# A change to a kernel

A Trainium2 kernel in Tile. Each change is traced through the code before it is run; then its result is given, and at the end why.

## The inputs

From the reference program:

~~~python
D_MODEL = 2048
BATCH = 1
SEQ = 256
DEPTH = 2
GRID_W = 64
CTX_LEN = 256
N_MIXERS = 3
EXPAND = 2
D_BRANCH = EXPAND * D_MODEL
FNET_GROUPS = 16
FNET_GROUP_DIM = D_BRANCH // FNET_GROUPS
ATTN_HEAD_DIM = 64
ATTN_Q_HEADS = D_BRANCH // ATTN_HEAD_DIM
ATTN_KV_HEADS = 8
ATTN_GROUP = ATTN_Q_HEADS // ATTN_KV_HEADS
WINDOW = 128
ATTN_BLOCK = 128
ROPE_BASE = 10000.0
GMLP_CHUNK = 128
GMLP_GROUPS = 16
GMLP_GROUP_DIM = D_BRANCH // GMLP_GROUPS
EPS = 1e-6
NEG_INF = -1e30
kernel_name = 'hybrid_fnet_swa_gmlp_prefix_dit'
_drawn_inputs = setup_inputs
def setup_inputs(seed: int = 0) -> dict:
    key = jax.random.key(seed)
    ks = jax.random.split(key, 18)
    n_of = [len(range(m, DEPTH, N_MIXERS)) for m in range(N_MIXERS)]
    kvw2 = 2 * ATTN_KV_HEADS * ATTN_HEAD_DIM
    def nrm(k, shape, s):
        return jax.random.normal(k, shape, jnp.float32) * s
    return {
        'x': nrm(ks[0], (BATCH, SEQ, D_MODEL), 1.0),
        'c': nrm(ks[1], (BATCH, D_MODEL), 1.0),
        'ctx': nrm(ks[2], (BATCH, CTX_LEN, D_MODEL), 1.0),
        'c_ctx': nrm(ks[3], (D_MODEL,), 1.0),
        'norm_g': 1.0 + nrm(ks[4], (DEPTH, D_MODEL), 0.02),
        'ada_w': nrm(ks[5], (DEPTH, D_MODEL, 3 * D_MODEL), 0.5 * D_MODEL ** -0.5),
        'ada_b': nrm(ks[6], (DEPTH, 3 * D_MODEL), 0.02),
        'w_out': nrm(ks[7], (DEPTH, D_BRANCH, D_MODEL), D_BRANCH ** -0.5),
        'fnet_w_in': nrm(ks[8], (n_of[0], D_MODEL, 2 * D_BRANCH), D_MODEL ** -0.5),
        'fnet_w_mix': nrm(ks[9], (n_of[0], FNET_GROUPS, FNET_GROUP_DIM, FNET_GROUP_DIM), FNET_GROUP_DIM ** -0.5),
        'attn_w_in': nrm(ks[10], (n_of[1], D_MODEL, 2 * D_BRANCH + kvw2), D_MODEL ** -0.5),
        'attn_sink': nrm(ks[11], (n_of[1], ATTN_Q_HEADS), 0.5),
        'gmlp_w_in': nrm(ks[12], (n_of[2], D_MODEL, 3 * D_BRANCH), D_MODEL ** -0.5),
        'gmlp_w_s': nrm(ks[13], (n_of[2], GMLP_GROUPS, GMLP_CHUNK, GMLP_CHUNK), GMLP_CHUNK ** -0.5),
        'gmlp_b_s': 1.0 + nrm(ks[14], (n_of[2], GMLP_GROUPS, GMLP_CHUNK), 0.02),
        'gmlp_ln_g': 1.0 + nrm(ks[15], (n_of[2], D_BRANCH), 0.02),
        'gmlp_ln_b': nrm(ks[16], (n_of[2], D_BRANCH), 0.02),
        'final_g': 1.0 + nrm(ks[17], (D_MODEL,), 0.02),
    }
def setup_inputs(seed=0):
    import zlib
    import numpy as np
    out = dict(_drawn_inputs(seed))
    spreads = {}
    factors = {'ctx': 4.084, 'norm_g': 8.0, 'ada_b': 4.499, 'attn_sink': 8.0, 'final_g': 2.823}
    for name, (base, spread) in spreads.items():
        noise = np.random.default_rng([zlib.crc32(name.encode()), seed]).standard_normal(out[name].shape)
        drawn = base * np.exp(spread * noise) if base else spread * noise
        out[name] = __import__('jax').numpy.asarray(drawn.astype(out[name].dtype))
    for name, factor in factors.items():
        out[name] = (out[name] * factor).astype(out[name].dtype)
    return out
~~~

## The kernel

This version passes the check below. Parts that the changes do not touch are left out, as marked.

~~~python
from contextlib import ExitStack, nullcontext
import numpy as np
import concourse.bass as bass
import concourse.tile as tile
from concourse import mybir
from concourse._compat import with_exitstack
from concourse.masks import make_identity
F32 = mybir.dt.float32
F32R = mybir.dt.float32r
AF = mybir.ActivationFunctionType
ALU = mybir.AluOpType
AX = mybir.AxisListType
P = 128
D = 2048
KT = D // P
DB = 4096
NB = DB // P
N = 256
G = 16
GD = 256
NE = 6
EPS = 1e-6
@with_exitstack
def tile_dit(ctx: ExitStack, tc: tile.TileContext, a: dict, out: bass.AP):
    nc = tc.nc
    V, S, PE, GP = nc.vector, nc.scalar, nc.tensor, nc.gpsimd
    const = ctx.enter_context(tc.tile_pool(name="const", bufs=1))
    rawp = ctx.enter_context(tc.tile_pool(name="raw", bufs=3))
    wsp = ctx.enter_context(tc.tile_pool(name="ws", bufs=6))
    actp = ctx.enter_context(tc.tile_pool(name="act", bufs=20))
    pp = ctx.enter_context(tc.tile_pool(name="ps", bufs=8, space=bass.MemoryType.PSUM))
    dram = ctx.enter_context(tc.tile_pool(name="dram", bufs=1, space=bass.MemoryType.DRAM))
    def psum():
        return pp.tile([P, 512], F32, tag="ps", name="ps")
    def raw(src, q=None):
        t = rawp.tile([P, D], F32, tag="raw", name="raw")
        n = src.shape[-1]
        last_dma[0] = (q or nc.sync).dma_start(t[:, :n], src).ins
        return t
    last_dma = [None]
    def act(dt=F32):
        return actp.tile([P, 512], dt, tag="act", name="act")
    def cload(name, shape, q=None, pool=const):
        t = pool.tile(shape, F32, tag=name, name=name)
        (q or nc.gpsimd).dma_start(t, a[name])
        return t
    def split(h, l, src):
        S.copy(h, src)
        V.tensor_tensor(l, src, h.bitcast(F32), op=ALU.subtract)
    def ws(name, dt=F32):
        return wsp.tile([P, 1024], dt, tag="ws", name=name)
    def half_split(t, i):
        h, l = ws("wh", F32R), ws("wl", F32R)
        cast[0] = S.copy(h, t[:, i * 1024 : (i + 1) * 1024]).ins
        V.tensor_tensor(l, t[:, i * 1024 : (i + 1) * 1024], h.bitcast(F32), op=ALU.subtract)
        return h, l
    cast = [None]
    def ws_split(t):
        return [half_split(t, i) for i in range(2)]
    def mm3(o, wh, wl, xh, xl, start, stop):
        PE.matmul(o, wh, xh, start=start, stop=False)
        PE.matmul(o, wh, xl, start=False, stop=False)
        return PE.matmul(o, wl, xh, start=False, stop=stop).ins
    epsd = const.tile([P, 1], F32, name="epsd")
    GP.memset(epsd, EPS)
    def root(r, v, t, src, bias=None, between=lambda: None):
        first = S.activation(t, src, AF.Sqrt, bias=epsd if bias is None else bias, scale=1.0 / D).ins
        vi = V.tensor_scalar(v, src, 1.0 / D, EPS if bias is None else bias, op0=ALU.mult, op1=ALU.add).ins
        with tc.issue_after(vi):
            between()
        V.reciprocal(r, t)
        V.tensor_tensor(t, r, r, op=ALU.mult)
        V.scalar_tensor_tensor(t, t, -0.5, v, op0=ALU.mult, op1=ALU.mult)
        return first, V.scalar_tensor_tensor(r, t, 1.5, r, op0=ALU.add, op1=ALU.mult).ins
    ident = const.tile([P, P], F32, name="ident")
    make_identity(nc, ident)
    ones = const.tile([P, 1], F32, name="ones")
    GP.memset(ones, 1.0)
    mhalf = const.tile([P, 4], F32, name="mhalf")
    GP.memset(mhalf, -0.5)
    def bcast_rows(r4, dst):
        o = psum()
        for t in range(4):
            PE.matmul(o[:, t * P : (t + 1) * P], r4[:, t : t + 1].broadcast_to([P, P]), ident, start=True, stop=True)
        S.copy(dst, o)
    gs0 = const.tile([P, KT, 2], F32, name="gs0")
    sh0 = const.tile([P, KT, 2], F32, name="sh0")
    gt0 = const.tile([P, KT, 2], F32, name="gt0")
    gs1 = const.tile([P, KT, 2], F32, name="gs1")
    sh1 = const.tile([P, KT, 2], F32, name="sh1")
    gt1 = const.tile([P, KT, 1], F32, name="gt1")
# ... lines 92 to 95 left out
    root_set = const.tile([P, 1], F32, name="root_set")
    S.activation(root_set, epsd, AF.Sqrt)
    sel = const.tile([P, 2], F32, name="sel")
    V.tensor_reduce(sel, ident.rearrange("p (c s) -> p s c", s=32)[:, 0:2, :], axis=AX.X, op=ALU.add)
    def load_uh(g, kh, ld=raw):
        v = ld(a["wu"][g, kh])[:, : 8 * 2 * 127].rearrange("p (k s c) -> p k s c", k=8, s=2)
        m = wsp.tile([P, 8, 127], F32, tag="ws", name="wm")
        V.tensor_tensor(m, v[:, :, 0, :], v[:, :, 1, :], op=ALU.subtract)
        V.tensor_tensor(v[:, :, 0, :], v[:, :, 0, :], v[:, :, 1, :], op=ALU.add)
        return v[:, :, 0, :], m
    def wf(name, dt=F32):
        return wfp.tile([P, 1024], dt, tag="wf", name=name)
    def split_uh(v, m, nms=("m", "p")):
        fl = {}
        for nm, t in [(nm, {"m": m, "p": v}[nm]) for nm in nms]:
            l, h = (wf(f"w{nm}{x}", F32R)[:, : 8 * 127].rearrange("p (k c) -> p k c", k=8) for x in "lh")
            split(h, l, t)
            fl[nm] = (h, l)
        return fl
    def raw_u(src):
        ucnt[0] += 1
        if ucnt[0] % 4:
            return raw(src)
        t = rawu.tile([P, D], F32, tag="rawu", name="rawu")
        nc.sync.dma_start(t[:, : src.shape[-1]], src)
        return t
    ucnt = [0]
    def load_u(g):
        return [split_uh(*f) for f in [load_uh(g, kh, raw_u) for kh in range(2)]]
    lay0 = ctx.enter_context(ExitStack())
    adap = lay0.enter_context(tc.tile_pool(name="ada", bufs=1))
    hxp = lay0.enter_context(tc.tile_pool(name="hx", bufs=14))
    c32 = adap.tile([P, KT, 32], F32, name="c32")
# ... lines 129 to 131 left out
    def hxt(dt=F32):
        return hxp.tile([P, 512], dt, tag="hx", name="hx")
    def h_tile(k):
        return hxt(F32R) if k in outer else act(F32R)
    r_bc = adap.tile([P, 512], F32, name="r_bc")
# ... lines 137 to 140 left out
    sx = sta.enter_context(tc.tile_pool(name="sx", reuse_waits="tile", bufs=1))
    zd = [dram.tile([P, 512], F32, name=f"zd{b}") for b in range(NE)]
    wu0 = []
    with tc.tile_pool(name="st", reuse_waits="tile", bufs=1, side="right") as st, ExitStack() as sts:
        dm = sx.tile([P, 2, N], F32, name="dm")
        ss = st.tile([P, 4, 4], F32, name="ss")
        rr = st.tile([P, 4], F32, name="rr")
        f0 = st.tile([P, KT, 2], F32, name="f0")
        sh16 = st.tile([P, KT, 2], F32, name="sh16")
# ... lines 150 to 152 left out
        def raw_st(src):
            n = ring[0] % ring[1]
            ring[0] += 1
            if n < 3:
                t = rawp.tile([P, D], F32, tag="raw", name="raw")
            elif n < 5:
                t = st.tile([P, D], F32, tag="raw2", name="raw2", bufs=2)
            else:
                t = r3[0].tile([P, D], F32, tag="raw3", name="raw3")
            load(t[:, : src.shape[-1]], src)
            return t
        def load(dst, src):
            with tc.issue_after(last_dma[0]) if last_dma[0] else nullcontext():
                last_dma[0] = nc.sync.dma_start(dst, src).ins
        extp = []
        def ext(dt=F32):
            return extp[0].tile([P, 512], dt, tag="ext", name="ext")
# ... lines 170 to 174 left out
        def ada_load(n):
            i, which, kg = strips[n]
            adat[n] = raw_st(a["awp"][which, i, kg])
        for t in range(4):
            xn.append(sx.tile([P, D], F32, tag="xn", name="xn", bufs=4))
# ... lines 180 to 186 left out
        def pinned():
            return tc.issue_after(pe_end[0]) if pe_end[0] else nullcontext()
        def square(t, n=2, b=0):
            w = 2048 // n
            for c, f in enumerate((S, V)):
                dump = wsp.tile([P, 1024], F32, tag="ws", name="dump")[:, 0:w]
                x = xn[t][:, (b + c) * w : (b + c + 1) * w]
                o = ss[:, t, b + c : b + c + 1]
                if f is S:
                    S.activation(dump, x, AF.Square, accum_out=o)
                else:
                    V.tensor_tensor_reduce(dump, x, x, 1.0, 0.0, ALU.mult, ALU.add, o)
        def norm(s, between=lambda: None, under=lambda: None):
            q = slice(2 * s, 2 * s + 2)
            s2 = st.tile([P, 2], F32, name=f"s2{s}")
            with tc.issue_after(rend[0]) if s else nullcontext():
                V.tensor_reduce(s2, ss[:, q, 0 : 2 if s else 4], axis=AX.X, op=ALU.add)
            v, r, t = (st.tile([P, 2], F32, name=f"r{n}{s}") for n in "vrt")
            chain = root(r, v, t, s2, None, between)[1]
            dh = sx.tile([P, 2, N], F32R, name=f"dh{s}")
            dl = sx.tile([P, 2, N], F32R, name=f"dl{s}")
# ... lines 208 to 217 left out
        def xsplit(t, c):
            h, l = (sx.tile([P, 512], F32R, tag=f"xs{j}", name=f"xs{j}", bufs=4) for j in range(2))
            split(h, l, xn[t][:, c * 512 : (c + 1) * 512])
            xs[t, c] = (h, l)
        def dft(s, c):
            xv = [xs.pop((2 * s + tt, c)) for tt in range(2)]
            dh, dl = dd[s]
            for kp in (2 * c, 2 * c + 1):
                o = psum()
                for kk in range(2):
                    for tt in range(2):
                        q = slice((kp % 2) * N + kk * P, (kp % 2) * N + (kk + 1) * P)
                        pe_end[0] = mm3(o[:, kk * N : (kk + 1) * N], xv[tt][0][:, q], xv[tt][1][:, q], dh[:, tt, :], dl[:, tt, :], tt == 0, tt == 1)
                rawx[kp][s] = act()
                S.copy(rawx[kp][s], o)
        xT = [[None, None] for _ in range(8)]
        def turn_x(s, kps):
            o = {kp: psum() for kp in kps}
            for tt in range(2):
                for kp in kps:
                    for kk in range(2):
                        pe_end[0] = PE.transpose(o[kp][:, kk * N + tt * P : kk * N + (tt + 1) * P], xn[2 * s + tt][:, (2 * kp + kk) * P : (2 * kp + kk + 1) * P], ident).ins
            return o
        def copy_x(s, kp, o):
            xT[kp][s] = hxt() if kp < 4 else act()
            if kp % 2:
                S.copy(xT[kp][s], o)
            else:
                V.tensor_copy(xT[kp][s], o)
        def x_load(kp):
            t = xT[kp][1] = hxt()
            load(t.rearrange("p (k n) -> p k n", k=2), a["xT"][:, 2 * kp : 2 * kp + 2, N : 2 * N])
# ... lines 250 to 264 left out
        def rows_of(which):
            r = st.tile([P, 512], F32, tag="rows", name="rows")
            S.copy(r, oa.pop(which))
            return r
        def turn():
# ... lines 270 to 276 left out
            mod = st.tile([P, 4, 2], F32, tag="mod", name="mod")
# ... lines 278 to 284 left out
        def z_load(i):
            if i:
                t = [wf("wr"), wf("wr"), (ws if i == 2 else wf)("wr")]
            else:
                t = [sx.tile([P, D], F32, tag="xn", name="xn", bufs=4) for _ in range(2)]
                t = [t[0][:, 0:1024], t[0][:, 1024:2048], t[1][:, 0:1024]]
            for j in range(2):
                load(t[j], a["wz0"][i, :, j * 1024 : (j + 1) * 1024])
            load(t[2].rearrange("p (b c) -> p b c", b=NE - 4), a["wz"][0 : NE - 4, :, i * 512 : (i + 1) * 512].rearrange("b p c -> p b c"))
            return t
        def z_split(i, t):
            h, l = ((wf if i % 2 else ws)(n, F32R) for n in ("wh", "wl"))
            split(h, l, t)
            return h, l
        def z_w(i, t, half):
            p = z_split(i, t[half])
            if half == 0:
                q = z_split(i, t[2])
                zb[i] = [tuple(x[:, b * 512 : (b + 1) * 512] for x in q) for b in range(NE - 4)]
            for j in (2 * half, 2 * half + 1):
                zw[4 * i + j] = [
                    *(tuple(t[:, (j % 2) * 512 + b * P : (j % 2) * 512 + (b + 1) * P] for t in p) for b in range(4)),
                    *(tuple(t[:, j * P : (j + 1) * P] for t in q) for q in zb[i]),
                ]
# ... lines 309 to 311 left out
        def z_x(k):
            h, l = (ext(F32R), ext(F32R)) if k else (hxt(F32R), hxt(F32R))
            for s in range(2):
                q = slice(s * N, (s + 1) * N)
                t = xT[k // 2][s][:, (k % 2) * N : (k % 2 + 1) * N]
                V.scalar_tensor_tensor(t, t, gs0[:, k, s : s + 1], r_bc[:, q], op0=ALU.mult, op1=ALU.mult)
                S.activation(h[:, q], t, AF.Identity, bias=sh0[:, k, s : s + 1])
                z_l[k] = V.scalar_tensor_tensor(l[:, q], t, sh0[:, k, s : s + 1], h[:, q].bitcast(F32), op0=ALU.add, op1=ALU.subtract).ins
            zx[k] = (h, l)
        def z_step(k, bs=range(NE)):
            if not zo:
                zo.extend(psum() for _ in range(NE))
            with pinned():
                for b in bs:
                    pe_end[0] = mm3(zo[b], *zw[k][b], *zx[k], k == 0, k == KT - 1)
            if NE - 1 in bs:
                zx.pop(k)
# ... lines 329 to 408 left out
        wfp = us.enter_context(tc.tile_pool(name="wfp", reuse_waits="tile", bufs=8))
        extp.append(sts.enter_context(tc.tile_pool(name="extp", reuse_waits="tile", bufs=10, side="right")))
        r3.append(sts.enter_context(tc.tile_pool(name="raw3", reuse_waits="tile", bufs=1, side="right")))
        ub = us.enter_context(tc.tile_pool(name="ub", reuse_waits="tile", bufs=1))
        ch = ub.tile([P, 4, P], F32R, name="ch")
        cl = ub.tile([P, 4, P], F32R, name="cl")
        ring[:] = 0, 6
        for i in range(4):
            for j in range(4):
# ... lines 418 to 436 left out
                if i == 2 and j == 2:
                    cst = wsp.tile([P, 4, P], F32, tag="ws", name="cst")
# ... lines 439 to 450 left out
    uc = us.enter_context(tc.tile_pool(name="uc", reuse_waits="tile", bufs=2, side="right"))
    mk = cload("mk", [96, G], pool=adap)
    wsr = wsp.tile([P, 512], F32, tag="ws", name="wsr")
# ... lines 454 to 459 left out
    ua = us.enter_context(tc.tile_pool(name="ua", reuse_waits="tile", bufs=2))
    def load_m(g):
        m = uc.tile([P, 2, GD], F32, tag="m", name="m", bufs=1) if g else wsp.tile([P, 2, GD], F32, tag="ws", name="m")
        (nc.scalar if g else nc.gpsimd).dma_start(m, a["wm"][g])
        mt = wsp.tile([P, 2, GD], F32, tag="ws", name="mt")
        lr = uc.tile([P, 2, GD], F32R, tag="ml", name="ml")
        mh = uc.tile([P, 2, GD], F32R, tag="mh", name="mh")
# ... lines 467 to 477 left out
        pqh = ua.tile([P, 512], F32R, tag="pqh", name="pqh")
        pql = ua.tile([P, 512], F32R, tag="pql", name="pql")
        split(pqh, pql, o)
        sp = ua.tile([96, GD], F32R, tag="sp", name="sp")
# ... lines 482 to 485 left out
    fd = [dram.tile([P, 512], F32, name=f"fd{b}") for b in range(NB)]
    rawu = us.enter_context(tc.tile_pool(name="rawu", reuse_waits="tile", bufs=1))
    up = us.enter_context(tc.tile_pool(name="up", reuse_waits="tile", bufs=2))
    asp = up.tile([96, 2, 130], F32R, name="asp", bufs=1)
    for g in range(G):
        w = load_u(g) if g else wu0
        if g == 0:
            am = []
            for i in range(2):
                mh = up.tile([P, 2, P], F32R, name=f"mh{i}", bufs=1)
                ml = up.tile([P, 2, P], F32R, name=f"ml{i}", bufs=1)
# ... lines 497 to 503 left out
        def part(xs, ks=range(KT)):
            for nm, c0, c1 in xs:
                if nm not in oa:
                    oa[nm] = psum()[0:127, 0 : 2 * (c1 - c0)].rearrange("p (s j) -> p s j", s=2)
            for k in ks:
                for nm, c0, c1 in xs:
                    wh, wl = w[k // 8][nm]
                    h, l = hx[k]
                    mm3(oa[nm], wh[:, k % 8, :], wl[:, k % 8, :], h[:, :, c0:c1], l[:, :, c0:c1], k == 0, k == KT - 1)
# ... lines 513 to 517 left out
        if g == 0:
# ... lines 519 to 522 left out
            osl = up.tile([32, 2, 130], F32, name="osl", bufs=1)
            S.copy(osl, o2[32:64])
            osp = up.tile([32, 2, 130], F32, name="osp", bufs=1)
# ... lines 526 to 537 left out
        ph = up.tile([127, 2, 130], F32R, tag="aph", name="aph")
        pl = up.tile([127, 2, 130], F32R, tag="apl", name="apl")
        split(ph, pl, oa["p"])
        def mix(g=g, mh=mh, ml=ml, ph=ph, pl=pl, pqh=pqh, pql=pql, sp=sp):
            for db in range(2):
# ... lines 543 to 551 left out
                gsb = up.tile([P, 2, P], F32, tag="gsb", name="gsb")
                S.copy(gsb, gv)
                ft = up.tile([P, 2, N], F32, tag="ft", name="ft")
# ... lines 555 to 561 left out
    def ada_done(i):
        layer, which, dst = ((0, 2, gt0), (1, 1, gs1), (1, 0, sh1), (1, 2, gt1))[i]
        ns = dst.shape[-1]
        V.tensor_tensor(dst, acc[:, i, 0, :, 0:ns], acc[:, i, 1, :, 0:ns], op=ALU.add)
        V.tensor_tensor(dst, dst, adab[:, layer, which, :, 0:ns], op=ALU.add)
        if (layer, which) == (1, 1):
            V.scalar_tensor_tensor(dst, dst, 1.0, ng[:, 1], op0=ALU.add, op1=ALU.mult)
    def ada_jobs():
        for pieces in ((0,), (1, 2, 3)):
            for kh in range(2):
                cb = adat.tile([P, 2, 1024], F32, tag="cb", name="cb")
# ... lines 573 to 589 left out
    adat = lay0.enter_context(tc.tile_pool(name="adat", bufs=1))
    junk = adat.tile([P, 1024], F32, name="junk")
    acc = adat.tile([P, 4, 2, KT, 2], F32, name="acc")
    with tc.tile_pool(name="yp", reuse_waits="tile", bufs=32) as ypool:
        ys = []
        for b in range(NB):
            y = ypool.tile([P, 512], F32, tag="y", name="y")
# ... lines 597 to 599 left out
        def make_hs(k):
            xt = act()
            hs_end[2] = nc.gpsimd.dma_start(xt, a["xT"][:, k, :]).ins
            h, l = h_tile(k), h_tile(k)
            for s in range(2):
                q = slice(s * N, (s + 1) * N)
                t = xt[:, q]
                V.scalar_tensor_tensor(t, t, gs0[:, k, s : s + 1], r_bc[:, q], op0=ALU.mult, op1=ALU.mult)
                hs_end[1] = S.activation(h[:, q], t, AF.Identity, bias=sh0[:, k, s : s + 1]).ins
                hs_end[0] = V.scalar_tensor_tensor(l[:, q], t, sh0[:, k, s : s + 1], h[:, q].bitcast(F32), op0=ALU.add, op1=ALU.subtract).ins
            hs.append((h, l))
        with tc.tile_pool(name="zp", reuse_waits="tile", bufs=2) as zp:
            def z_out(b, o):
                y = ys[b]
                z = zp.tile([P, 512], F32, tag="z", name="z")
                S.activation(z, o, AF.Silu)
                V.tensor_tensor(y, y, z, op=ALU.mult)
                if b >= NE + 4:
                    with tc.issue_after(hs_end[0]) if b < NE + 8 else nullcontext():
                        for _ in range(2 if b % 4 == 2 else 1):
                            next(ada)
            o4 = [psum() for _ in range(4)]
            for kg in range(4):
                wr = rawp.tile([P, D], F32, tag="raw", name="raw")
# ... lines 624 to 641 left out
            for b in range(NE):
                z = zp.tile([P, 512], F32, tag="z", name="z")
# ... lines 644 to 658 left out
        def y_split0(i):
            for j in range(2):
                h, l = hxt(F32R), hxt(F32R)
                split(h, l, ys[i % 16 * 2 + j])
                yy[i, j] = (h, l)
# ... lines 664 to 686 left out
        for i in range(32):
# ... lines 688 to 700 left out
            if i == 31:
                kv_raw = raw(a["wkv"][0])
                kv_h = wsp.tile([P, 1024], F32R, tag="ws", name="wh")
                kv_l = wsp.tile([P, 1024], F32R, tag="ws", name="wl")
# ... lines 705 to 713 left out
    x1d = dram.tile([2, P, D], F32, name="x1d")
    gated = dram.tile([1, D], F32, name="gated")
    vd = dram.tile([8, 32, 16, 64], F32, name="vd")
    def x1_turn(tb, c):
        o = psum()
        for j in range(4):
            p_end[0] = PE.transpose(o[:, j * P : (j + 1) * P], x1[c * 4 + j][:, tb * P : (tb + 1) * P], ident).ins
        turned.append((tb, c, o))
    def x1_out(tb, c, o, pool=None):
        t = pool.tile([P, 512], F32, tag="xo", name="xo", bufs=4) if pool else act()
        S.copy(t, o)
        nc.scalar.dma_start(x1d[tb, :, c * 512 : (c + 1) * 512], t)
# ... lines 726 to 728 left out
    gr = const.tile([KT, P], F32, name="gr")
# ... lines 730 to 737 left out
        for _ in range(2):
# ... lines 739 to 744 left out
    qr, qv, qt = (const.tile([P, 4], F32, name=f"q{n}") for n in "rvt")
# ... lines 746 to 750 left out
        for _ in range(2):
            x1_out(*turned.pop(0))
    with tc.issue_after(p_end[0]):
        for tb in range(2):
# ... lines 755 to 765 left out
        for tb in range(2):
            x1_turn(tb, 3)
    lay0.close()
    l1c = ctx.enter_context(tc.tile_pool(name="l1c", reuse_waits="tile", bufs=1))
# ... lines 770 to 772 left out
    nsink = l1c.tile([P, 64], F32, name="nsink")
    V.tensor_scalar(nsink, sink, -1.0, None, op0=ALU.mult)
    def roped(dst, src, tb, pool, tag="rt", eng=V):
        t2 = pool.tile([P, 512], F32, tag=tag, name="rt")
        sv = src.rearrange("p (h d) -> p h d", d=64)
        eng.tensor_tensor(dst.rearrange("p (h d) -> p h d", d=64), sv, rope[:, 0, tb, :].unsqueeze(1).broadcast_to([P, 8, 64]), op=ALU.mult)
        s4 = src.rearrange("p (h a t i) -> p h a t i", a=2, t=2, i=16)
        t4 = t2.rearrange("p (h a t i) -> p h a t i", a=2, t=2, i=16)
        sn = rope[:, 1, tb, :].rearrange("p (a t i) -> p a t i", a=2, t=2)
        for t in range(2):
            eng.tensor_tensor(t4[:, :, :, t, :], s4[:, :, :, 1 - t, :], sn[:, :, t, :].unsqueeze(1).broadcast_to([P, 8, 2, 16]), op=ALU.mult)
        eng.tensor_tensor(dst, dst, t2, op=ALU.add)
    with tc.tile_pool(name="h1", reuse_waits="tile", bufs=16) as h1p:
        hx1 = []
        kT = []
        with tc.tile_pool(name="kvp", reuse_waits="tile", bufs=2) as kvp:
            hc1 = []
            for k in range(KT):
                hx = h1p.tile([P, 512], F32R, tag="h1", name="h1")
                hc = kvp.tile([P, 512], F32R, tag="h1c", name="h1c", bufs=16)
                t = kvp.tile([P, 512], F32, tag="ht", name="ht")
# ... lines 794 to 821 left out
            for tb in range(4):
                t = kvp.tile([P, 512], F32, tag="v", name="v", bufs=4)
# ... lines 824 to 826 left out
                t = kvp.tile([P, 512], F32, tag="kr", name="kr", bufs=4)
# ... lines 828 to 841 left out
        oA, curw, kg1, yh = [], [None], [0], []
        with tc.tile_pool(name="ye", reuse_waits="tile", bufs=6) as yep, ExitStack() as ats:
            at = ats.enter_context(tc.tile_pool(name="at", reuse_waits="tile", bufs=2))
# ... lines 845 to 847 left out
            def w1_next():
                n = kg1[0]
                kg1[0] += 1
                if n % 2 == 0:
                    raw1[0] = raw(a["wo1a"][n // 2])
                return half_split(raw1[0], n % 2)
            def y_split(k):
                if k < 6:
                    t = yep.tile([P, 512], F32R, tag='ye', name='ye')
                elif k < 14 or 26 <= k < 28:
                    t = act(F32R)
                else:
                    t = (h1p if k < 26 else fin[0]).tile([P, 512], F32R, tag="h1" if k < 26 else "ys", name="ys", bufs=16 if k < 26 else 6)
                split(t[:, 0:N], t[:, N : 2 * N], y1[k // 2][:, (k % 2) * N : (k % 2 + 1) * N])
                yh.append(t)
            def o1_step(k, os_, wh, wl):
                while len(yh) <= min(k + 2, NB - 1) and (len(yh) < 28 or fin):
                    y_split(len(yh))
                for tb in range(2):
                    mm3(os_[tb], yh[k][:, tb * P : (tb + 1) * P], yh[k][:, N + tb * P : N + (tb + 1) * P], wh, wl, k == 0, k == NB - 1)
            now, posts, rests, turns = [-1], [], [], {}
            def prep_kk(hk):
                kkh = at.tile([P, 512], F32R, tag="kkh", name="kkh")
                kkl = at.tile([P, 512], F32R, tag="kkl", name="kkl")
                b = (hk % 2) * 64
                src = kT[hk // 2][b : b + 64, :]
                with tc.issue_after(kk_hold[0]) if hk < 2 else nullcontext():
                    for c in (0, 64):
                        S.copy(kkh[c : c + 64, :], src)
                for c in (0, 64):
                    (GP if hk else V).tensor_tensor(kkl[c : c + 64, :], src, kkh[b : b + 64, :].bitcast(F32), op=ALU.subtract)
                kk[hk] = (kkh, kkl)
            def finish_q(hk, oq):
                qr = []
                for tb in range(2):
                    t = act()
                    if hk == 0:
                        roped(t, oq[tb], tb, actp, "act")
                    else:
                        t0 = act()
                        S.copy(t0, oq[tb])
                        roped(t, t0, tb, actp, "act", GP)
                    qr.append(t)
                if now[0] < 0:
# ... lines 892 to 898 left out
            def q_turn(p2, qr):
                o = psum()
                for pr in range(2):
                    for tb in range(2):
                        c = (p2 * 2 + pr) * P
                        PE.transpose(o[:, (pr * 2 + tb) * P : (pr * 2 + tb + 1) * P], qr[tb][:, c : c + P], ident)
                return o
            def q_cast(hk, p2, o):
                qa = at.tile([P, 512], F32R, tag="qa", name="qa")
                qb = at.tile([P, 512], F32R, tag="qb", name="qb")
                S.copy(qa[0:64, :], o[0:64, :])
                S.copy(qb[64:128, :], o[64:128, :])
                def low():
                    V.tensor_tensor(qa[64:128, :], o[0:64, :], qa[0:64, :].bitcast(F32), op=ALU.subtract)
                    V.tensor_tensor(qb[0:64, :], o[64:128, :], qb[64:128, :].bitcast(F32), op=ALU.subtract)
                qq[hk, p2] = (qa, qb)
                second(low)
            def units():
# ... lines 917 to 923 left out
                for kind, n in order:
                    if kind == "q":
                        oq = []
                        for kg in range(4):
                            for i in range(2):
                                yield kind, n, kg * 2 + i, oq
                    elif kind == "o":
                        yield kind, n, 0, None
                    else:
# ... lines 933 to 940 left out
            def prep(u):
                kind, n, i, _ = u
                if kind == "o":
                    if i == 1:
                        return None
                    return w1_next()
                src = (kind, n, i // 2)
                if src not in raws1:
                    raws1[src] = raw(a["wq"][n, i // 2] if kind == "q" else a["wz1"][n])
                return half_split(raws1[src], i % 2)
            ready = {}
            def w_cast(n):
                if n >= len(ulist) or n in ready:
                    return
                kind, b, i, _ = ulist[n]
# ... lines 956 to 960 left out
                else:
# ... lines 962 to 964 left out
                    t, i = raws1[src], i % 2
                h = ws("wh", F32R)
                cast[0] = S.copy(h, t[:, i * 1024 : (i + 1) * 1024]).ins
                ready[n] = [h, None, t[:, i * 1024 : (i + 1) * 1024]]
            def w_low(n):
                if n < len(ulist) and ready[n][1] is None:
                    ready[n][1] = ws("wl", F32R)
                    V.tensor_tensor(ready[n][1], ready[n][2], ready[n][0].bitcast(F32), op=ALU.subtract)
            def w_prep(n):
                w_cast(n)
                w_low(n)
            def second(f):
                if now[0] < 0:
                    f()
                else:
                    rests.append((now[0], f))
            def post(f):
                if now[0] < 0:
                    f()
                else:
                    posts.append((now[0] + 1, f))
            def emit_unit():
# ... lines 987 to 993 left out
                if kind == "o":
                    if n == 0 and i == 0:
                        oA.extend([psum(), psum()])
                    for i in range(2):
                        o1_step(n * 2 + i, oA, *(t[:, i * 512 : (i + 1) * 512] for t in w))
                    return
                wh, wl = w
                if kind == "q":
                    if i == 0:
                        o += [psum(), psum()]
                    for j in range(2):
                        k = i * 2 + j
                        q = slice(j * 512, (j + 1) * 512)
                        for tb in range(2):
                            mm3(o[tb], hx1[k][:, tb * P : (tb + 1) * P], hx1[k][:, N + tb * P : N + (tb + 1) * P], wh[:, q], wl[:, q], k == 0, k == KT - 1)
                    if i == 7:
                        post(lambda: finish_q(n, o))
                else:
                    if i == 0:
                        o.append(psum())
                    for k in range(i * 8, i * 8 + 8):
                        q = slice((k % 8) * P, (k % 8 + 1) * P)
                        for part in (0, 1) if k < KT - 1 else (1, 0):
                            if part == 0:
                                PE.matmul(o[0], wh[:, q], hx1[k], start=k == 0, stop=k == KT - 1)
                            else:
                                PE.matmul(o[0][:, 0:N], wl[:, q], hx1[k][:, 0:N], start=False, stop=False)
                    if i == 1:
                        post(lambda: finish_z(n, o[0]))
            def finish_z(n, o):
                if n % 4 == 0:
                    szs[n // 4] = at.tile([P, 4, N], F32, tag="th", name="th", bufs=1)
                th = szs[n // 4][:, n % 4, :]
                zs = at.tile([P, N], F32, tag="zs", name="zs", bufs=3)
                S.copy(zs, o[:, N : 2 * N])
                def total():
                    V.tensor_tensor(zs, o[:, 0:N], zs, op=ALU.add)
                    S.activation(th, zs, AF.Tanh, scale=0.5)
                    rests.append((now[0] + 1, lambda: V.scalar_tensor_tensor(th, th, 1.0, zs, op0=ALU.add, op1=ALU.mult)))
                second(total)
# ... lines 1034 to 1047 left out
            def s_max(i):
                so = hds[i]
                mx = at.tile([P, 2], F32, tag="mx", name="mx")
                for tb in range(2):
                    V.tensor_tensor_reduce(so[tb], so[tb], mask[:, tb, :], -0.125, nsink[:, i : i + 1], ALU.add, ALU.min, mx[:, tb : tb + 1])
                hds[i] = mx, so
            def s_exp(i):
                mx, so = hds[i]
                pt = at.tile([P, 2, 512], F32, tag="p", name="p")
                sm = at.tile([P, 2], F32, tag="sm", name="sm")
                es = at.tile([P, 2], F32, tag="es", name="es")
                for tb in range(2):
                    S.activation(pt[:, tb, :], so[tb], AF.Exp, bias=mx[:, tb : tb + 1], scale=-1.0, accum_out=sm[:, tb : tb + 1])
                S.activation(es, mx, AF.Exp, bias=sink[:, i : i + 1])
                hds[i] = pt, sm, es
            def s_norm(i):
                pt, sm, es = hds.pop(i)
                V.tensor_tensor(sm, sm, es, op=ALU.add)
                V.reciprocal(sm, sm)
                for tb in range(2):
                    S.activation(pt[:, tb, :], pt[:, tb, :], AF.Copy, scale=sm[:, tb : tb + 1])
                pts[i] = pt
            pall = at.tile([P, 2, 16, 4, 2, 32], F32, tag="pall", name="pall", bufs=1)
            vrep = [None]
            def load_v(hk):
                vrep[0] = at.tile([P, 16, 64], F32, tag="vr", name="vr", bufs=1)
                for b in range(4):
                    nc.gpsimd.dma_start(vrep[0][b * 32 : b * 32 + 32], vd[hk])
            def x_turn(i):
                V.transpose(pall[:, i % 2, :, i // 2 % 4].rearrange("p b t i -> p t b i"), pts.pop(i).rearrange("p t (b j) -> p t b j", j=32))
            def stage_o(oo, half):
                for b in range(half * 8, half * 8 + 8):
                    for hh in range(2):
                        for g in range(4):
                            q = slice(g * 32, g * 32 + 32)
                            PE.matmul(oo[g][hh * 64 : hh * 64 + 64, 0:N], vrep[0][q, b, :], pall[q, hh, b].rearrange("p k t i -> p (k t i)"), start=b == 0, stop=b == 15)
            def emit_y(hk, oo):
                th = szs.pop(hk)
                for p2 in range(2):
                    y1.append(act())
                    for g in range(4):
                        dst, z = (x.rearrange("p k (t g i) -> p k t g i", t=2, g=4)[:, :, :, g, :] for x in (y1[-1].rearrange("p (k n) -> p k n", k=2), th[:, p2 * 2 : p2 * 2 + 2]))
                        src = oo[g][:, p2 * P : (p2 + 1) * P].rearrange("p (k t i) -> p k t i", k=2, t=2)
                        V.scalar_tensor_tensor(dst, src, 0.5, z, op0=ALU.mult, op1=ALU.mult)
# ... lines 1092 to 1099 left out
            def run(jobs):
                for p in [p for p in jobs if p[0] <= now[0]]:
                    jobs.remove(p)
                    p[1]()
            early = (16, 24, 32, 40, 48, 56)
            share = (1, 2, 2, 2, 2, 2, 2, 2)
            with tc.manual_schedule(engines=engines):
# ... lines 1107 to 1113 left out
                for i in range(64):
                    now[0], m = i, share[i % 8] + (i > 61 or i == 2)
                    oo = None
                    s_max(i)
# ... lines 1118 to 1127 left out
                    run(rests)
                    if i % 8 == 0 and i:
                        oo = [psum() for _ in range(4)]
                        stage_o(oo, 0)
# ... lines 1132 to 1138 left out
                    if i in early:
                        while len(yh) < 2 * early.index(i) + 2:
                            y_split(len(yh))
                    for _ in range(m - 1):
                        w_low(pos[0] + 2)
# ... lines 1144 to 1155 left out
            with tc.tile_pool(name="fin", reuse_waits="tile", bufs=1) as fp:
                fin.append(fp)
                gbc = fp.tile([P, D], F32, name="gbc")
                nc.gpsimd.dma_start(gbc, gated.broadcast_to([P, D]))
                x2 = []
                for tb in range(2):
                    x2.append([act() for _ in range(4)])
                    for c in range(4):
                        nc.gpsimd.dma_start(x2[tb][c], x1d[tb, :, c * 512 : (c + 1) * 512])
                fg = fp.tile([P, D], F32, name="fg")
                nc.gpsimd.dma_start(fg, a["fg"].broadcast_to([P, D]))
                ss = fp.tile([P, 10], F32, name="ss")
                def evac(tb, cb, o):
                    q, t, x = slice(cb * 512, (cb + 1) * 512), act(), x2[tb][cb]
                    V.tensor_tensor(t, o, gbc[:, q], op=ALU.mult)
                    V.tensor_tensor(x, x, t, op=ALU.add)
                    S.activation(t, x, AF.Square, accum_out=ss[:, tb * 4 + cb : tb * 4 + cb + 1])
                    GP.tensor_tensor(x, x, fg[:, q], op=ALU.mult)
                def part(tb, j, o):
                    q, t, x = slice(1536 + j * 256, 1792 + j * 256), act()[:, 0:256], x2[tb][3][:, j * 256 : (j + 1) * 256]
                    V.tensor_tensor(t, o, gbc[:, q], op=ALU.mult)
                    V.tensor_tensor(x, x, t, op=ALU.add)
                    S.activation(t, x, AF.Square, accum_out=ss[:, 8 + j : 9 + j])
                def known(tb, w, src, b):
                    t = fp.tile([P, 1], F32, tag=f"kn{w}{tb}", name="kn")
                    if w > 1:
                        V.tensor_reduce(t, src, axis=AX.X, op=ALU.add)
                        src = t
                    u = fp.tile([P, 1], F32, tag=f"ku{w}{tb}", name="ku")
                    V.tensor_scalar(u, src, 1.0 / D, b, op0=ALU.mult, op1=ALU.add)
                    return u
                for k in range(28, NB, 2):
                    w = w1_next()
                    for i in range(2):
# ... lines 1190 to 1193 left out
                for kg in range(16):
                    w = ws_split(raw(a["wo1b"][kg]))
                    for j in range(2):
                        k = kg * 2 + j
                        wh, wl = w[j]
                        for tb in range(2):
                            for c in range(2):
                                q = slice(c * 512, (c + 1) * 512)
                                mm3(o[tb][c], yh[k][:, tb * P : (tb + 1) * P], yh[k][:, N + tb * P : N + (tb + 1) * P], wh[:, q], wl[:, q], k == 0, k == NB - 1)
                for tb in range(2):
                    for c in range(2):
                        evac(tb, 1 + c, o[tb][c])
                o = [psum() for _ in range(2)]
                def step(k, tb, wh, wl, q=slice(0, 512)):
                    mm3(o[tb][:, q], yh[k][:, tb * P : (tb + 1) * P], yh[k][:, N + tb * P : N + (tb + 1) * P], wh[:, q], wl[:, q], k == 0, k == (NB - 1, NB - 5)[tb])
                def finish(tb, col, base):
                    r, v, t = (fp.tile([P, 1], F32, name=f"f{n}{tb}") for n in "rvt")
                    root(r, v, t, ss[:, col : col + 1], base)
                    if tb:
                        scale(0, first[0], (0, 1, 3))
                        scale(1, r, (2, 0, 3, 1))
                    else:
                        scale(0, r, (2,))
                        first.append(r)
                first = []
                def scale(tb, r, cs):
                    for c in cs:
                        t = x2[tb][c]
                        if c == 3 and tb:
                            V.scalar_tensor_tensor(t, t, r, fg[:, c * 512 : (c + 1) * 512], op0=ALU.mult, op1=ALU.mult)
                        elif c == 2 or tb and c == 1:
                            V.tensor_scalar(t, t, r, None, op0=ALU.mult)
                        else:
                            S.activation(t, t, AF.Copy, scale=r)
                        (nc.scalar if tb and c == 1 else nc.sync).dma_start(out[tb * P : (tb + 1) * P, c * 512 : (c + 1) * 512], t)
                held = []
                for kg in range(8):
                    t = raw(a["wo1c"][kg])
                    if kg < 5:
                        w = [(h[:, q], l[:, q]) for h, l in ws_split(t) for q in (slice(0, 512), slice(512, 1024))]
                    else:
                        w = []
                        for i in range(2):
                            if kg * 2 + i < 13:
                                for j in range(2):
                                    h, l = act(F32R), act(F32R)
                                    split(h, l, t[:, (i * 2 + j) * 512 : (i * 2 + j + 1) * 512])
                                    w.append((h, l))
                            else:
                                h, l = half_split(t, i)
                                w += [(h[:, q], l[:, q]) for q in (slice(0, 512), slice(512, 1024))]
                    for j in range(4):
                        step(kg * 4 + j, 0, *w[j])
                        if kg < 5:
                            step(kg * 4 + j, 1, *w[j])
                        else:
                            held.append((kg * 4 + j, w[j]))
                evac(0, 3, o[0])
                base = [known(tb, 3, ss[:, tb * 4 : tb * 4 + 3], EPS) for tb in range(2)]
                S.activation(ss[:, 9:10], epsd, AF.Sqrt)
                finish(0, 3, base[0])
                for k, w in held[:-4]:
                    step(k, 1, *w)
                t, x = act(), x2[1][3]
                V.tensor_tensor(t, o[1], gbc[:, 1536:2048], op=ALU.mult)
                V.tensor_tensor(x, x, t, op=ALU.add)
                for j in range(2):
                    oh = psum()[:, 0:256]
                    for i, (k, (wh, wl)) in enumerate(held[-4:]):
                        q = slice(j * 256, (j + 1) * 256)
                        mm3(oh, yh[k][:, P : 2 * P], yh[k][:, N + P : 2 * N], wh[:, q], wl[:, q], i == 0, i == 3)
                    part(1, j, oh)
                    if j == 0:
                        last = known(1, 1, ss[:, 8:9], base[1][:, 0:1])
                finish(1, 9, last)
def _perm():
    j = np.arange(N)
    return np.where(j <= 128, j, 384 - j)
def _tables():
# ... lines 1273 to 1291 left out
    an = (pos[:, :, None] * inv[None, None, :]).astype(f64)
    cs = np.stack([np.cos(an), np.cos(an)], 2).reshape(N, 64)
    sn = np.stack([-np.sin(an), np.sin(an)], 2).reshape(N, 64)
    t["rope"] = np.stack([cs, sn]).reshape(2, 2, P, 64).transpose(2, 0, 1, 3)
    q0, q1 = tok[:P], tok[P:]
    mask = np.zeros((P, 2, 512), f64)
# ... lines 1298 to 1302 left out
def _layout(i):
# ... lines 1304 to 1307 left out
    xp = np.concatenate([x[perm], ctx[perm]], 0)
    m["x2"] = xp
    m["xT"] = ac(xp.T.reshape(KT, P, 512).transpose(1, 0, 2))
    feat = lambda v: v.reshape(v.shape[:-1] + (-1, P))
    m["cc"] = ac(np.stack([i["c"][0].reshape(KT, P), i["c_ctx"].reshape(KT, P)], -1).transpose(1, 0, 2))
    b = i["ada_b"].reshape(2, 3, KT, P).transpose(3, 0, 1, 2)
# ... lines 1314 to 1328 left out
    m["wz0"] = ac(wf[:, DB : DB + 512].reshape(4, 4, P, 512).transpose(0, 2, 1, 3).reshape(4, P, D))
    m["wz"] = ac(wf[:, DB + 512 :].reshape(KT, P, NB - 4, P).transpose(2, 1, 0, 3).reshape(NB - 4, P, D))
    wo = i["w_out"][0]
    m["wo0"] = ac(wo.reshape(16, 2, P, 2, 1024).transpose(3, 0, 2, 1, 4).reshape(2, 16, P, D))
# ... lines 1333 to 1337 left out
    m["wq"] = ac(wa[:, :DB].reshape(4, 4, P, 8, 512).transpose(3, 0, 2, 1, 4).reshape(8, 4, P, D))
    m["wz1"] = ac(wa[:, DB + 1024 :].reshape(KT, P, NB, P).transpose(2, 1, 0, 3).reshape(NB, P, D))
    w1 = i["w_out"][1]
    for nm, c0, kn, cn in (("wo1a", 0, 4, 512), ("wo1b", 512, 2, 1024), ("wo1c", 1536, 4, 512)):
        m[nm] = ac(w1[:, c0 : c0 + cn].reshape(NB // kn, kn, P, cn).transpose(0, 2, 1, 3).reshape(NB // kn, P, D))
    m["sink"] = ac(np.broadcast_to(i["attn_sink"][0], (P, 64)))
    m["fg"] = ac(i["final_g"].reshape(1, D))
    return m
_OUT = (N, D)
def kernel(**inputs):
    import concourse.bacc as bacc
    from concourse.bass_utils import run_bass_kernel_spmd
    inputs = {k: np.asarray(v) for k, v in inputs.items()}
    arrays = _layout(inputs)
    nc = bacc.Bacc("TRN2", target_bir_lowering=False, num_devices=1)
    aps = {k: nc.dram_tensor(f"in_{k}", v.shape, F32, kind="ExternalInput").ap() for k, v in arrays.items()}
    out = nc.dram_tensor("out_0", _OUT, F32, kind="ExternalOutput").ap()
    with tile.TileContext(nc, schedule_with_timeline_sim=True) as tc:
        tile_dit(tc, aps, out)
    r = run_bass_kernel_spmd(nc, [{f"in_{k}": v for k, v in arrays.items()}], core_ids=[0])
    return r.results[0]["out_0"][np.argsort(_perm())][None]
~~~

## The check

Each version is built for the chip and then run in the instruction-level simulator with its race detector on. The run must end, and the outputs must be finite and agree with the reference within bounds. A version can fail by a data race, a semaphore race, a deadlock, NaN or inf, wrong values, a read of memory that it has not written, or a refusal by the build. The simulator fills memory that was never written with NaN and refuses most reads of bytes that still belong to an earlier tile. Tile gives a tile its slot at its first write; tiles of one tag take their slots in the order in which the code first writes them, while other ready work may be reordered; a deadlock over slots is found when the kernel is built.

## Change 1, to the kernel above

~~~diff
--- before.py
+++ after.py
@@ -1165,17 +1165,22 @@
                 fg = fp.tile([P, D], F32, name="fg")
                 nc.gpsimd.dma_start(fg, a["fg"].broadcast_to([P, D]))
                 ss = fp.tile([P, 10], F32, name="ss")
+                def add(x, o, q):
+                    V.tensor_tensor(o, o, gbc[:, q], op=ALU.mult)
+                    V.tensor_tensor(x, x, o, op=ALU.add)
+                def square(x, n):
+                    dump = act()
+                    S.activation(dump[:, 0 : x.shape[-1]], x, AF.Square, accum_out=ss[:, n : n + 1])
                 def evac(tb, cb, o):
-                    q, t, x = slice(cb * 512, (cb + 1) * 512), act(), x2[tb][cb]
-                    V.tensor_tensor(t, o, gbc[:, q], op=ALU.mult)
-                    V.tensor_tensor(x, x, t, op=ALU.add)
-                    S.activation(t, x, AF.Square, accum_out=ss[:, tb * 4 + cb : tb * 4 + cb + 1])
-                    GP.tensor_tensor(x, x, fg[:, q], op=ALU.mult)
+                    q, x = slice(cb * 512, (cb + 1) * 512), x2[tb][cb]
+                    add(x, o, q)
+                    square(x, tb * 4 + cb)
+                    if cb < 3:
+                        GP.tensor_tensor(x, x, fg[:, q], op=ALU.mult)
                 def part(tb, j, o):
-                    q, t, x = slice(1536 + j * 256, 1792 + j * 256), act()[:, 0:256], x2[tb][3][:, j * 256 : (j + 1) * 256]
-                    V.tensor_tensor(t, o, gbc[:, q], op=ALU.mult)
-                    V.tensor_tensor(x, x, t, op=ALU.add)
-                    S.activation(t, x, AF.Square, accum_out=ss[:, 8 + j : 9 + j])
+                    x = x2[tb][3][:, j * 256 : (j + 1) * 256]
+                    add(x, o, slice(1536 + j * 256, 1792 + j * 256))
+                    square(x, 8 + j)
                 def known(tb, w, src, b):
                     t = fp.tile([P, 1], F32, tag=f"kn{w}{tb}", name="kn")
                     if w > 1:
@@ -1205,23 +1210,15 @@
                         evac(tb, 1 + c, o[tb][c])
                 o = [psum() for _ in range(2)]
                 def step(k, tb, wh, wl, q=slice(0, 512)):
-                    mm3(o[tb][:, q], yh[k][:, tb * P : (tb + 1) * P], yh[k][:, N + tb * P : N + (tb + 1) * P], wh[:, q], wl[:, q], k == 0, k == (NB - 1, NB - 5)[tb])
+                    return mm3(o[tb][:, q], yh[k][:, tb * P : (tb + 1) * P], yh[k][:, N + tb * P : N + (tb + 1) * P], wh[:, q], wl[:, q], k == 0, k == (NB - 1, NB - 5)[tb])
                 def finish(tb, col, base):
                     r, v, t = (fp.tile([P, 1], F32, name=f"f{n}{tb}") for n in "rvt")
                     root(r, v, t, ss[:, col : col + 1], base)
-                    if tb:
-                        scale(0, first[0], (0, 1, 3))
-                        scale(1, r, (2, 0, 3, 1))
-                    else:
-                        scale(0, r, (2,))
-                        first.append(r)
-                first = []
-                def scale(tb, r, cs):
-                    for c in cs:
+                    for c in (2, 0, 3, 1):
                         t = x2[tb][c]
-                        if c == 3 and tb:
+                        if c == 3:
                             V.scalar_tensor_tensor(t, t, r, fg[:, c * 512 : (c + 1) * 512], op0=ALU.mult, op1=ALU.mult)
-                        elif c == 2 or tb and c == 1:
+                        elif c == 2:
                             V.tensor_scalar(t, t, r, None, op0=ALU.mult)
                         else:
                             S.activation(t, t, AF.Copy, scale=r)
@@ -1243,7 +1240,7 @@
                                 h, l = half_split(t, i)
                                 w += [(h[:, q], l[:, q]) for q in (slice(0, 512), slice(512, 1024))]
                     for j in range(4):
-                        step(kg * 4 + j, 0, *w[j])
+                        tb0_end = step(kg * 4 + j, 0, *w[j])
                         if kg < 5:
                             step(kg * 4 + j, 1, *w[j])
                         else:
@@ -1252,16 +1249,16 @@
                 base = [known(tb, 3, ss[:, tb * 4 : tb * 4 + 3], EPS) for tb in range(2)]
                 S.activation(ss[:, 9:10], epsd, AF.Sqrt)
                 finish(0, 3, base[0])
-                for k, w in held[:-4]:
-                    step(k, 1, *w)
-                t, x = act(), x2[1][3]
-                V.tensor_tensor(t, o[1], gbc[:, 1536:2048], op=ALU.mult)
-                V.tensor_tensor(x, x, t, op=ALU.add)
+                with tc.issue_after(tb0_end):
+                    for k, w in held[:-4]:
+                        held_end = step(k, 1, *w)
+                add(x2[1][3], o[1], slice(1536, 2048))
                 for j in range(2):
                     oh = psum()[:, 0:256]
-                    for i, (k, (wh, wl)) in enumerate(held[-4:]):
-                        q = slice(j * 256, (j + 1) * 256)
-                        mm3(oh, yh[k][:, P : 2 * P], yh[k][:, N + P : 2 * N], wh[:, q], wl[:, q], i == 0, i == 3)
+                    with tc.issue_after(held_end):
+                        for i, (k, (wh, wl)) in enumerate(held[-4:]):
+                            q = slice(j * 256, (j + 1) * 256)
+                            held_end = mm3(oh, yh[k][:, P : 2 * P], yh[k][:, N + P : 2 * N], wh[:, q], wl[:, q], i == 0, i == 3)
                     part(1, j, oh)
                     if j == 0:
                         last = known(1, 1, ss[:, 8:9], base[1][:, 0:1])
~~~

### Trace

**Step 1. The hunks in order.**
- `evac`, `part`: the products go into the PSUM tile itself through a new `add`. A new `square` takes an `act` slot for its dump. Column block 3 no longer gets the GpSimd multiply by `fg`.
- `step` now returns the `.ins` that `mm3` gives.
- `finish` absorbs `scale`. The list `first` is gone, and both token blocks use the order (2, 0, 3, 1).
- The wo1c loop keeps `tb0_end`, the last matmul of token block 0.
- The tail wraps the `held[:-4]` steps in `tc.issue_after(tb0_end)`, and the last four in `tc.issue_after(held_end)`. The tags involved are `act` (20 slots), `ws` (6) and `ps` (8).

**Step 2. Is `V.tensor_tensor(o, o, gbc[:, q], ...)` legal?** It has one PSUM input, one SBUF input and an fp32 PSUM output. The Trainium skill's PSUM page allows VectorE one PSUM tensor input and 4-byte writes. The following `V.tensor_tensor(x, x, o, ...)` also has only one PSUM input. Shapes: `o` is 512 wide with a 512-wide `q`; `oh` is 256 wide with slice 1536..1792 or 1792..2048. All of them match. The writer of `o` is the completed accumulation chain, ordered by the tile's dependencies. No later matmul adds onto the scaled `o`: `o[1]` ends at `k == NB - 5` = 27, and the last four k go to the fresh tile `oh`. This closes.

**Step 3. Does every column block still get `fg` exactly once?** Blocks 1 and 2 come through `evac(tb, 1 + c, ...)` with `cb < 3`, so GpSimd multiplies them. Block 3 of token block 0 skips GpSimd and gets `V.scalar_tensor_tensor(t, t, r, fg[:, ...])` under `c == 3`. Block 3 of token block 1 never passes `evac` and gets the same line. The call for block 0 is in left-out lines. The square is issued before the GpSimd multiply in code order, so it reads `x` unscaled as before.

**Step 4. Are the sums and removed names consistent?** `square(x, tb * 4 + cb)` writes columns 0..3 for token block 0 and 4..6 for token block 1. `square(x, 8 + j)` writes 8 and 9. `S.activation(ss[:, 9:10], epsd, AF.Sqrt)` writes 9 earlier in code order and is overwritten at j = 1, before `finish(1, 9, last)`. `finish(0, 3, ...)` reads column 3, written by `evac(0, 3, o[0])`. The DMA line kept at the end of the loop uses `tb`, `c` and `t`, all bound in `finish`. `scale` and `first` have no remaining printed use. Values hold.

**Step 5. What does `issue_after(tb0_end)` order?** At the end of the loop `tb0_end` is the third matmul of `step(31, 0, ...)`. Every PE instruction of `step(20, 1)` through `step(27, 1)` now has an edge to it. Previously these steps stood later in the code, but nothing ordered them after token block 0: they write `o[1]`, while the others write `o[0]`. The scheduler was free to bring them forward. Question: does anything before `tb0_end` need a held step to have run? The held steps are readers of weight tiles, so slot counts decide it.

**Step 6. The `ws` tiles of the tail.** `half_split` serves kg * 2 + i = 13, 14, 15, two tiles each, so 6 tiles for 6 slots. Earlier `ws` tiles, from kg 0..4, are read by both token blocks inside the loop (`if kg < 5: step(kg * 4 + j, 1, ...)`), so they are released without any held step. The `ws` tag fits exactly.

**Step 7. The `act` tiles of the tail.** Live in `act` when kg = 5 begins:
- `x2`: `[act() for _ in range(4)]` for two token blocks, 8 tiles. They are loaded before the matmuls and read until the output DMAs in `finish`. None can be released earlier, since `finish(0)` follows the completed `o[0]`.
- `yh`: `y_split` uses `act` for `k < 14 or 26 <= k < 28` beyond the first six, so k = 6..13 (8 tiles) and 26, 27 (2 tiles). The first eight end with wo1c step k = 13 at kg = 3, on both token blocks. Tiles 26 and 27 are read by `step(26, ...)` and `step(27, ...)`, so they stay.

That leaves 8 + 2 = 10 held and 10 free out of 20. The temporaries of `evac` precede in code order and drain on their own; the `y1` tiles have been split already.

**Step 8. First, middle and last trip of the weight allocation.** The branch `kg * 2 + i < 13` allocates `h, l = act(F32R), act(F32R)`:
- kg = 5, i = 0: k = 20, 21, four tiles, 14 in use.
- kg = 5, i = 1: k = 22, 23, four tiles, 18 in use.
- kg = 6, i = 0, j = 0: k = 24, two tiles, 20 in use.
- kg = 6, i = 0, j = 1: k = 25, two tiles, 22 needed.

The constant is `bufs=20`, and the kernel before the change passes. The disagreement resolves through step 5: there the pair of k = 20 is released once `step(20, 0)` and `step(20, 1)` have read it, and the second can be scheduled as soon as k = 19 of `o[1]` is done. Its two slots then serve k = 25.

**Step 9. The same point after the change.** The split for k = 25 waits for two `act` slots. Candidates:
- `x2`: needs `finish`, which for token block 0 needs `o[0]` complete, so after `tb0_end`.
- `yh[26]`, `yh[27]`: have token-block-1 readers in `held`, after `tb0_end`.
- Weights of k = 20..24: each has `step(k, 1)` in `held[:-4]`, now after `tb0_end`.

And `tb0_end` is k = 31 of the same accumulation in `o[0]`, which cannot precede `step(25, 0)`, which reads the k = 25 weights. The cycle is: k = 25 weights → slot → `step(20, 1)` → `tb0_end` → `step(25, 0)` → k = 25 weights. Could later `act` tiles take slots first and change the picture? They are first written after k = 25's by tag order, so they neither help nor get ahead. No reordering breaks the cycle, because every arc is a data, slot or explicit edge.

**Step 10. The remaining place.** `issue_after(held_end)` around the last four k: at j = 0 `held_end` is `step(27, 1)`, at j = 1 it is the last matmul of j = 0. Both are earlier in code, and the weights k = 28..31 sit in `ws`. `held` has 12 entries, so `held[:-4]` is nonempty and `held_end` is bound. No further cycle arises here.

**Step 11. Weighing.** The arithmetic, operands and names hold. The slot cycle of step 9 does not depend on the schedule: 22 `act` tiles must be live together where 20 slots exist, once token block 1 may not run ahead. It would be met while the build allocates slots, before any simulation. The remaining doubt is an earlier release that the left-out lines might hide. The forecast is a deadlock.

Verdict before the run: it deadlocks (chance of passing: 8 in 100).

### Result

The version deadlocked.

~~~text
DeadlockException: Deadlock detected!
Tile act_16640 (needed by I-16642, InstTensorCopy from kernel.py::48) is waiting for a slot of tag 'act' (without tag= or offset=, a tile's tag is its name) of pool 'act' (bufs=20); all of that tag's slots are held by act_15609, act_15618, act_15789, act_15790, act_15791, act_15792, act_15797, act_15798, act_15799, act_15800, act_16606, act_16607, act_16610, act_16611, act_16614, act_16615, act_16618, act_16619, act_16636, act_16637.
If the tiles on a line above must be live at the same time, raise bufs= for their tag or give some of them another tag.
  line 1352, in kernel: with tile.TileContext(nc, schedule_with_timeline_sim=True) as tc:
~~~

## Trying a fix

Step 9 found it. act_16640 is the high half for k = 25; the 20 holders are eight x2 tiles, likely yh[26] and yh[27] (act_15609, act_15618), and five weight pairs, act_16606 to act_16637. A repair must free one pair before tb0_end; running step(20, 1) inside the loop needs no extra space.

~~~diff
--- before.py
+++ after.py
@@ -1242,5 +1242,5 @@
                     for j in range(4):
                         tb0_end = step(kg * 4 + j, 0, *w[j])
-                        if kg < 5:
+                        if kg * 4 + j < 21:
                             step(kg * 4 + j, 1, *w[j])
                         else:
~~~

Both readers of the k = 20 pair now come before step(21, 0) in code, with no edge to tb0_end, so its two slots serve k = 25: eight x2, two yh and ten weight tiles make 20. The later dump of evac(0, 3) waits for step(21, 1), which needs only tb0_end and o[1]. held keeps eleven entries and its last four. The remaining risk is a fault in the PSUM products or the tail that the deadlock hid. Chance of passing: 88 in 100.

The patched version passed the check.

The run confirms that the build finds a slot for every `act` tile and that values and races pass; the patched version was not run on a chip. The patch cures the fault and adds no edge. Freeing a pair before `tb0_end` is not the only repair, as the try has it: the message also names a larger `bufs=` or another tag for some of the tiles, where memory allows. The patch gives up a small part of the change: `step(20, 1)` is no longer held behind `tb0_end`, and only steps 21 to 27 of `held[:-4]` are. That the `k = 20` slots go to `k = 25` is not printed.

## Why change 1 failed

The message shows a tile that waits for a slot of its tag while all the slots are held. A holder is released only after the last instruction that uses it. Here the last readers of the weight pairs were put behind an instruction that itself needs the waiting pair, as step 9 traced. In the kernel before, no explicit edge held the token-block-1 steps back, so `step(20, 1)` could run early and free its pair.

On a chip. The build stops while the instructions are being ordered, so no program exists and nothing reaches a chip.

The trace in hindsight. Step 9 decided it, on the counts of steps 7 and 8, which hold.

The result settles the doubt kept in step 11: no left-out line frees an `act` slot earlier. It also agrees with step 6, since the message names only `act`, not `ws`. The claim in step 8 that the k = 20 slots served k = 25 in the kernel before is an inference from its pass; that order is not printed. Step 3 left the block 0 call to left-out lines. The patched version passed with the PSUM products and the tail edges still in place, so the deadlock hid no second fault that the check finds.

To carry over. When an added `tc.issue_after` holds back the last readers of tiles that share a tag, count every tile of that tag live up to the instruction waited on, and check that the chain leading to it needs no more slots of that tag than are free or can be freed before that instruction.
